# A change to a kernel

A Trainium2 kernel in Tile. Each change is traced through the code before it is run; then its result is given, and at the end why.

## The inputs

From the reference program:

~~~python
D_MODEL = 1024
BATCH = 1
SEQ = 1024
DEPTH = 1
CHUNK = 64
Q_BLOCK = 128
EPS = 1e-6
POOL_WIDTH = D_MODEL // 4
POOL_WINDOWS = (2, 4, 8, 16)
POOL_GROUPS = len(POOL_WINDOWS)
POOL_GROUP = POOL_WIDTH // POOL_GROUPS
GLA_WIDTH = D_MODEL // 4
GLA_HEADS = 4
GLA_HEAD_DIM = GLA_WIDTH // GLA_HEADS
GLA_GATE_RANK = 16
GLA_TAU = 16.0
FOX_WIDTH = D_MODEL - POOL_WIDTH - GLA_WIDTH
FOX_HEAD_DIM = 64
FOX_HEADS = FOX_WIDTH // FOX_HEAD_DIM
D_FF = ((-(-8 * D_MODEL // 3)) + 255) // 256 * 256
IN_SIZES = (POOL_WIDTH,
            GLA_WIDTH, GLA_WIDTH, GLA_WIDTH, GLA_WIDTH,
            GLA_GATE_RANK,
            FOX_WIDTH, FOX_WIDTH, FOX_WIDTH,
            FOX_HEADS)
IN_WIDTH = sum(IN_SIZES)
N_MIXERS = 3
PLE_DIM = 256
MLA_HEADS = 16
MLA_Q_LORA = 384
MLA_KV_LORA = 256
MLA_NOPE = 64
MLA_ROPE = 32
MLA_V = 64
MLA_WIDTH = MLA_HEADS * MLA_V
MLA_IN = MLA_Q_LORA + MLA_KV_LORA + MLA_ROPE + MLA_WIDTH
ROPE_THETA = 10000.0
CONV_WIDTH = 3
CONV_DIM = D_MODEL
def setup_inputs(seed=0):
    out = dict(first_inputs(seed))
    for name, value in second_inputs(seed + 1).items():
        if name != "x":
            out[name + "_2"] = value
    return out
def setup_inputs(seed=0):
    import zlib
    import numpy as np
    out = dict(_drawn_inputs(seed))
    spreads = {}
    factors = {'ln1': 3.611,
     'b_a': 4.171,
     'gla_gn': 8.0,
     'ln2': 4.472,
     'ln_f': 2.897,
     'norm_g_2': 8.0,
     'mla_q_norm_2': 8.0,
     'mla_kv_norm_2': 8.0,
     'p_2': 4.55,
     'ple_proj_2': 4.549,
     'ple_gate_2': 8.0}
    for name, (base, spread) in spreads.items():
        noise = np.random.default_rng([zlib.crc32(name.encode()), seed]).standard_normal(out[name].shape)
        drawn = base * np.exp(spread * noise) if base else spread * noise
        out[name] = __import__('jax').numpy.asarray(drawn.astype(out[name].dtype))
    for name, factor in factors.items():
        out[name] = (out[name] * factor).astype(out[name].dtype)
    return out
~~~

## The kernel

This version passes the check below. Parts that the changes do not touch are left out, as marked.

~~~python
from contextlib import ExitStack
import numpy as np
import concourse.bass as bass
import concourse.tile as tile
from concourse import mybir
from concourse.masks import make_identity
F32 = mybir.dt.float32
F32R = mybir.dt.float32r
I32 = mybir.dt.int32
AF = mybir.ActivationFunctionType
ALU = mybir.AluOpType
AX = mybir.AxisListType
PSUM = bass.MemoryType.PSUM
DRAM = bass.MemoryType.DRAM
P = 128
T = 1024
# ... lines 17 to 19 left out
SCALE = float(np.float32(96 ** -0.5))
def f(ap):
    return ap.bitcast(F32)
class K:
    def __init__(self, tc, I, out, dbg=None, upto=99):
        self.tc, self.nc, self.I, self.out, self.dbg = tc, tc.nc, I, out, dbg or {}
        self.upto = upto
    def pool(self, name, bufs=1, space=None, side=None):
        kw = {}
        if space is not None:
            kw["space"] = space
        else:
            if side:
                kw["side"] = side
        if space is not DRAM:
            kw["reuse_waits"] = "tile"
        return self.tc.tile_pool(name=name, bufs=bufs, **kw)
    def dump(self, name, ap, dst=None):
        if name in self.dbg:
            d = self.dbg[name]
            self.nc.sync.dma_start(d if dst is None else dst(d), ap)
    def split(self, hi, lo, src, scale=None):
        nc = self.nc
        if scale is None:
            nc.scalar.copy(hi, src)
            nc.vector.tensor_tensor(lo, src, f(hi), ALU.subtract)
        else:
            nc.scalar.activation(hi, src, AF.Copy, scale=scale)
            nc.vector.scalar_tensor_tensor(lo, src, scale, f(hi), ALU.mult, ALU.subtract)
    def mm3(self, ps, lh, ll, rh, rl, first, last):
        mm = self.nc.tensor.matmul
        mm(ps, lh, rh, start=first, stop=False)
        mm(ps, lh, rl, start=False, stop=False)
        mm(ps, ll, rh, start=False, stop=last)
    def rstd(self, x, width, junk, n=1, tag="n"):
        nc = self.nc
        ss = self.sm.tile([P, 1], F32, tag="ss", name="ss")
        r = self.sm.tile([P, 1], F32, tag="rr", name="rr")
        nc.scalar.activation(junk, x, AF.Square, accum_out=ss)
        nc.vector.tensor_scalar(ss, ss, 1.0 / width, EPS, ALU.mult, ALU.add)
        nc.gpsimd.tensor_tensor(r, ss, self.mhalf[:, 0:1], ALU.pow)
        return r
    def to_T(self, h, tb, hi, lo, pp, tag="tp"):
        nc = self.nc
        c, o = tb // 4, (tb % 4) * P
        for g in range(2):
            ps = pp.tile([P, 4, P], F32, tag=tag, name="tps")
            for k in range(4):
                nc.tensor.transpose(ps[:, k, :], h[:, (g * 4 + k) * P:(g * 4 + k + 1) * P], self.ident)
            self.split(hi[c][:, g * 4:g * 4 + 4, o:o + P], lo[c][:, g * 4:g * 4 + 4, o:o + P], ps)
    def t16(self):
        return [self.big.tile([P, 8, 512], F32R, tag="t16", name="t16") for _ in range(4)]
    def load_w(self, src, n, pool, hi_tag="whi", lo_tag="wlo", st_tag="wst", bufs=None):
        nc = self.nc
        st = self.stage.tile([P, 1024], F32, tag=st_tag, name="wst")
        nc.sync.dma_start(st[:, :n], src)
        hi = pool.tile([P, n], F32R, tag=hi_tag, name="whi")
        lo = pool.tile([P, n], F32R, tag=lo_tag, name="wlo")
        self.split(hi, lo, st[:, :n])
        return hi, lo
    def run(self):
        with ExitStack() as ctx:
            self.consts(ctx)
            if self.upto >= 0:
                self.phase0()
            if self.upto >= 1:
                self.fox()
            else:
                self.v_cm.__exit__(None, None, None)
            if self.upto >= 2:
                self.proj_o()
            if self.upto >= 3:
# ... lines 92 to 97 left out
    def consts(self, ctx):
        nc = self.nc
        I = self.I
# ... lines 101 to 103 left out
        self.sm = ctx.enter_context(self.pool("sm", bufs=4))
        self.open_big()
        self.stage = ctx.enter_context(self.pool("stage", bufs=2))
        self.ident = cp.tile([P, P], F32, tag="ident", name="ident")
        make_identity(nc, self.ident)
        self.identr = cp.tile([P, P], F32R, tag="identr", name="identr")
        nc.scalar.copy(self.identr, self.ident)
# ... lines 111 to 121 left out
        self.cmask = cp.tile([P, P], F32R, tag="cmask", name="cmask")
        cm = self.stage.tile([P, 1024], F32, tag="wst", name="cm")[:, :P]
        nc.sync.dma_start(cm, I["cmask"])
        nc.scalar.copy(self.cmask, cm)
# ... lines 126 to 129 left out
    def phase0(self):
        nc, I = self.nc, self.I
        dp = self.dp
        hT = self.t16()
        self.hi, self.lo = [hT[0], hT[2]], [hT[1], hT[3]]
        hi, lo = self.hi, self.lo
        self.qk_s = [[dp.tile([P, T], F32R, tag=f"qk{p}{j}", name=f"qk{p}{j}") for j in range(4)] for p in range(4)]
        self.aq_s = dp.tile([8, 4, T], F32R, tag="aq", name="aq")
        self.ak_s = dp.tile([8, 4, T], F32R, tag="ak", name="ak")
        self.mix_s = [[dp.tile([P, T], F32R, tag=f"mix{k}{j}", name=f"mix{k}{j}") for j in range(2)] for k in range(4)]
        self.v_cm = self.pool("fv")
        vp = self.v_cm.__enter__()
        self.V = vp.tile([P, 8, 8, P], F32R, tag="V", name="V")
        with ExitStack() as ctx:
            wp = ctx.enter_context(self.pool("w0", bufs=2))
# ... lines 145 to 150 left out
            with ExitStack() as c2:
# ... lines 152 to 154 left out
                for tb in range(8):
# ... lines 156 to 159 left out
                    nc.vector.scalar_tensor_tensor(h, x, r, g1, ALU.mult, ALU.mult)
                    self.to_T(h, tb, hi, lo, pt)
                for u in range(4):
                    whi = tw.tile([P, 8, 256], F32R, tag="twh", name="twh")
                    wlo = tw.tile([P, 8, 256], F32R, tag="twl", name="twl")
                    for hf in range(2):
                        st = self.stage.tile([P, 1024], F32, tag="wst", name="wst")
                        nc.sync.dma_start(st, I["win_m"][u, :, hf * 1024:(hf + 1) * 1024])
                        self.split(whi[:, hf * 4:hf * 4 + 4, :], wlo[:, hf * 4:hf * 4 + 4, :],
                                   st.rearrange("p (a b) -> p a b", b=256))
                    for tb in range(8):
                        c, o = tb // 4, (tb % 4) * P
                        ps = pm.tile([P, 512], F32, tag="mm", name="mm")
                        for kb in range(8):
                            self.mm3(ps[:, :256], hi[c][:, kb, o:o + P], lo[c][:, kb, o:o + P],
                                     whi[:, kb, :], wlo[:, kb, :], kb == 0, kb == 7)
# ... lines 176 to 179 left out
                        else:
                            h0 = (u - 2) * 4
                            pv = ps[:, :256].rearrange("p (a b) -> p a b", b=64)
                            self.split(self.V[:, tb, h0:h0 + 4, 0:64], self.V[:, tb, h0:h0 + 4, 64:128], pv)
            self.rope_tables()
            self.ple(pm)
            def proj(blk, m=P):
                whi, wlo = self.load_w(I["win_s"][blk], 1024, wp)
                whi = whi.rearrange("p (a b) -> p a b", b=P)
                wlo = wlo.rearrange("p (a b) -> p a b", b=P)
                for c in range(2):
                    ps = pm.tile([P, 512], F32, tag="mm", name="mm")
                    for kb in range(8):
                        self.mm3(ps[:m], whi[:, kb, :m], wlo[:, kb, :m], hi[c][:, kb, :], lo[c][:, kb, :],
                                 kb == 0, kb == 7)
                    yield c, ps
            ga = ctx.enter_context(self.pool("ga"))
            self.w_a_up = ga.tile([16, 256], F32, tag="w_a_up", name="w_a_up")
            nc.sync.dma_start(self.w_a_up, I["w_a_up"])
            self.gmask = ga.tile([P, P], I32, tag="gmask", name="gmask")
            nc.sync.dma_start(self.gmask, I["gmask"])
            alow = ga.tile([16, T], F32, tag="alow", name="alow")
            with self.pool("fg") as fg:
                ff = fg.tile([8, T], F32, tag="ff", name="ff")
                for c, ps in proj(0, 72):
                    nc.vector.tensor_copy(alow[:, c * 512:c * 512 + 512], ps[0:16, :])
                    nc.scalar.copy(ff[:, c * 512:c * 512 + 512], ps[64:72, :])
# ... lines 207 to 212 stand in the diff
                for b in range(2):
                    u = pl.tile([P, 16 + T], F32, tag="pu", name="pu")
                    nc.gpsimd.memset(u[:, 0:16], 0.0)
# ... lines 216 to 229 stand in the diff
        nc.scalar.activation(e, x, AF.Abs)
        nc.scalar.activation(e, e, AF.Exp, scale=-1.0)
        nc.scalar.activation(e, e, AF.Ln, bias=1.0)
        nc.vector.scalar_tensor_tensor(out, x, 0.0, e, ALU.min, ALU.subtract)
    def fox_gate(self, gl, ff):
        nc = self.nc
        e = gl.tile([8, T], F32, tag="ffe", name="ffe")
        F = gl.tile([8, T], F32, tag="ffF", name="ffF")
        nc.vector.tensor_scalar(ff, ff, self.b_f, None, ALU.add)
        self.log_sigmoid(ff, e, ff)
        nc.gpsimd.memset(e, 1.0)
        nc.vector.tensor_tensor_scan(F, e, ff, 0.0, ALU.mult, ALU.add)
        fh = gl.tile([8, T], F32R, tag="ffh", name="ffh")
        fl = gl.tile([8, T], F32R, tag="ffl", name="ffl")
        aq, ak = f(self.aq_s), f(self.ak_s)
        self.split(fh, fl, F)
        nc.sync.dma_start(aq[:, 0, :], f(fh))
        nc.sync.dma_start(aq[:, 1, :], f(fl))
# ... lines 248 to 251 left out
        nc.scalar.mul(nh, f(fh), -1.0)
        nc.scalar.mul(nl, f(fl), -1.0)
# ... lines 254 to 257 left out
    def gla(self, gl, proj, pm, pt, pg, alow, gv, sg):
# ... lines 259 to 267 left out
        S = [gl.tile([P, P], F32, tag=f"gS{i}", name=f"gS{i}") for i in range(3)]
        for t in S:
            nc.gpsimd.memset(t, 0.0)
        c16 = 1.0 / 16.0
        for b in range(2):
            q = gl.tile([P, T], F32, tag="gq", name="gq")
            k = gl.tile([P, T], F32, tag="gk", name="gk")
            for c, ps in proj(1 + 2 * b):
                nc.scalar.mul(q[:, c * 512:c * 512 + 512], ps, 0.125)
            for c, ps in proj(2 + 2 * b):
                nc.scalar.copy(k[:, c * 512:c * 512 + 512], ps)
            la = gl.tile([P, T], F32, tag="la", name="la")
            e = gl.tile([P, T], F32, tag="ge", name="ge")
            for c in range(2):
                ps = pm.tile([P, 512], F32, tag="mm", name="mm")
                nc.tensor.matmul(ps, self.w_a_up[:, b * P:(b + 1) * P], alow[:, c * 512:c * 512 + 512],
                                 start=True, stop=True)
                nc.vector.tensor_scalar(la[:, c * 512:c * 512 + 512], ps, self.b_a[:, b:b + 1], None, ALU.add)
            self.log_sigmoid(la, e, la)
            bc = gl.tile([P, T], F32, tag="bc", name="bc")
            nc.vector.tensor_tensor_scan(bc, smask, la, 0.0, ALU.mult, ALU.add)
# ... lines 289 to 291 left out
            nc.scalar.activation(dec, b3[:, :, 63], AF.Exp, scale=c16)
# ... lines 293 to 295 left out
            nc.scalar.activation(e, la, AF.Exp, scale=c16)
            nc.gpsimd.tensor_tensor(qi, q, e, ALU.mult)
            nc.scalar.activation(e, la, AF.Exp, scale=-c16)
            nc.gpsimd.tensor_tensor(ki, k, e, ALU.mult)
            nc.vector.tensor_tensor(d3, b3, b3[:, :, 63:64].to_broadcast([P, 16, 64]), ALU.subtract)
            nc.scalar.activation(e, la, AF.Exp, scale=-c16)
            nc.gpsimd.tensor_tensor(k, k, e, ALU.mult)
            nc.scalar.activation(e, bc, AF.Exp, scale=c16)
            nc.vector.tensor_tensor(q, q, e, ALU.mult)
            kt = gl.tile([P, 8, P], F32, tag="kt", name="kt")
            for g in range(2):
                ps = pt.tile([P, 4, P], F32, tag="tp", name="tps")
# ... lines 308 to 311 left out
            for tb in range(8):
                po = pg.tile([P, P], F32, tag="po", name="po")
                for hh in range(2):
# ... lines 315 to 320 left out
                    nc.tensor.matmul(po[:, hh * 64:hh * 64 + 64], at,
                                     gv[:, tb, b * P + hh * 64:b * P + hh * 64 + 64], start=(hh == 0), stop=False, skip_group_check=True)
                for n in range(2):
                    ch = tb * 2 + n
                    rt = slice(n * 64, n * 64 + 64)
                    if ch > 0:
                        nc.tensor.matmul(po[rt, :], q[:, ch * 64:ch * 64 + 64], S[ch % 3], start=False, stop=(n == 1),
                                         skip_group_check=True)
                    if ch < 15:
                        pk = pg.tile([P, P], F32, tag="pk", name="pk")
                        nc.tensor.matmul(pk, kt[rt, tb, :], gv[rt, tb, b * P:(b + 1) * P], start=True, stop=True)
                        for hh in range(2):
                            r = slice(hh * 64, hh * 64 + 64)
                            s0, s1 = S[ch % 3][r, r], S[(ch + 1) % 3][r, r]
                            if ch == 0:
                                nc.vector.tensor_copy(s1, pk[r, r])
                            else:
                                nc.vector.scalar_tensor_tensor(s1, s0, dec[r, ch:ch + 1], pk[r, r],
                                                               ALU.mult, ALU.add)
                nc.scalar.copy(o[:, tb, b * P:(b + 1) * P], po)
        gn = self.bcast(gl, "gla_gn", 256)
        mh = [gl.tile([P, T], F32R, tag=t, name="gmh") for t in ("la", "bc")]
        ml = [gl.tile([P, T], F32R, tag=t, name="gml") for t in ("ki", "qi")]
        for tb in range(8):
            sq = gl.tile([P, 256], F32, tag="gsq", name="gsq", bufs=2)
            ss = self.sm.tile([P, 4], F32, tag="gss", name="gss")
            rr = self.sm.tile([P, 4], F32, tag="grr", name="grr")
            ob = o[:, tb, :]
            nc.scalar.activation(sq, ob, AF.Square)
            nc.vector.tensor_reduce(ss, sq.rearrange("p (a b) -> p a b", b=64), axis=AX.X, op=ALU.add)
            nc.vector.tensor_scalar(ss, ss, 1.0 / 64, EPS, ALU.mult, ALU.add)
            nc.gpsimd.tensor_tensor(rr, ss, self.mhalf[:, 0:4], ALU.pow)
            o3 = ob.rearrange("p (a b) -> p a b", b=64)
            nc.vector.tensor_tensor(o3, o3, rr.rearrange("p (a b) -> p a b", b=1).to_broadcast([P, 4, 64]), ALU.mult)
            nc.vector.tensor_tensor(ob, ob, gn, ALU.mult)
            nc.vector.tensor_tensor(ob, ob, sg[:, tb, :], ALU.mult)
            ps = pt.tile([P, 4, P], F32, tag="tp", name="tps")
            for j in range(2):
                nc.tensor.transpose(ps[:, j, :], ob[:, j * P:(j + 1) * P], self.ident)
            for j in range(2):
                self.split(mh[j][:, tb * P:(tb + 1) * P], ml[j][:, tb * P:(tb + 1) * P], ps[:, j, :])
        for j in range(2):
            nc.sync.dma_start(f(self.mix_s[2 + j][0]), f(mh[j]))
            nc.sync.dma_start(f(self.mix_s[2 + j][1]), f(ml[j]))
    def pool_mix(self, gl, pm, b, u):
        nc = self.nc
        s = gl.tile([P, 16 + T], F32, tag="ps", name="ps")
        s2 = gl.tile([P, 16 + T], F32, tag="ps2", name="ps2")
        d = gl.tile([P, T], F32, tag="pd", name="pd")
        add = lambda o, a, c, w, r=slice(0, P): nc.gpsimd.tensor_tensor(o[r, 16:], a[r, 16:], c[r, 16 - w:16 - w + T], ALU.add)
        for t in (s, s2):
            nc.gpsimd.memset(t[:, 0:16], 0.0)
        hi2 = slice(64, P)
        add(s, u, u, 1)
        if b == 1:
            add(s2, s, s, 2)
            add(s, s2, s2, 4)
            add(s2, s, s, 8, hi2)
        else:
            add(s2, s, s, 2, hi2)
        nc.gpsimd.tensor_copy(s[hi2, 16:], s2[hi2, 16:])
        nc.vector.scalar_tensor_tensor(d, s[:, 16:], self.invw[:, b:b + 1], u[:, 16:], ALU.mult, ALU.subtract)
        nc.gpsimd.tensor_tensor(s[:, 16:32], s[:, 16:32], self.icnt[:, b, :], ALU.mult)
# ... lines 384 to 386 left out
        self.split(dh, dl, d)
        wh = gl.tile([P, P], F32R, tag="pwh", name="pwh")
        wl = gl.tile([P, P], F32R, tag="pwl", name="pwl")
        self.split(wh, wl, self.wpool[:, b, :])
        for c in range(2):
            cs = slice(c * 512, c * 512 + 512)
            ps = pm.tile([P, 512], F32, tag="mm", name="mm")
            self.mm3(ps, wh, wl, dh[:, cs], dl[:, cs], True, True)
            mh = gl.tile([P, 512], F32R, tag="pmh", name="pmh")
            ml = gl.tile([P, 512], F32R, tag="pml", name="pml")
# ... lines 397 to 434 stand in the diff
        nc.vector.reciprocal(rl, l.rearrange("p a b -> p (a b)"))
        ps = pp.tile([P, 4, P], F32, tag="tp", name="tps", bufs=2)
        nc.tensor.transpose(ps[:16, 0, :], rl, self.ident)
        rt = self.sm.tile([16, P], F32, tag="rt", name="rt", bufs=2)
        nc.scalar.copy(rt, ps[:16, 0, :])
        d = self.dp.tile([2, T], F32, tag=name, name=name)
        nc.sync.dma_start(d.rearrange("a (i p) -> (a i) p", p=P), rt)
        rb = ap.tile([P, T], F32, tag="rb", name="rb", bufs=1)
        for a in range(2):
            nc.sync.dma_start(rb[a * 64:(a + 1) * 64, :], d[a:a + 1, :].to_broadcast([64, T]))
        return rb
    def fox(self):
# ... lines 447 to 489 stand in the diff
            self.dump("mixl", f(self.ml[c]).rearrange("p a b -> p (a b)"), lambda d: d[c])
    def norm_T(self, x, g, pool, tb, hi, lo, pp, keep=None):
        nc = self.nc
        h = pool.tile([P, D], F32, tag="h", name="h", bufs=1) if keep is None else keep
        if keep is None:
            r = self.rstd(x, D, h)
        else:
            j = pool.tile([P, D], F32, tag="h", name="h", bufs=1)
            r = self.rstd(x, D, j)
        if g is None:
            nc.vector.tensor_scalar(h, x, r, None, ALU.mult)
        else:
            nc.vector.scalar_tensor_tensor(h, x, r, g, ALU.mult, ALU.mult)
        if hi is not None:
            self.to_T(h, tb, hi, lo, pp)
    def token_major(self, pm, lh, ll, wh, wl, tb, sl, ks):
        c, o = tb // 4, (tb % 4) * P
        ps = pm.tile([P, 512], F32, tag="mm", name="mm")
# ... lines 508 to 511 left out
    def proj_o(self):
        nc, I = self.nc, self.I
# ... lines 514 to 519 left out
        with self.pool("wo", bufs=8) as wp:
            w = [self.load_w(I["w_o"][k], D, wp) for k in range(8)]
# ... lines 522 to 526 left out
            for tb in range(8):
                for e in range(2):
                    sl = slice(e * 512, e * 512 + 512)
                    ps = self.token_major(self.pm, self.mh, self.ml, wh, wl, tb, sl, range(8))
                    x = self.x1[tb][:, sl]
                    nc.vector.tensor_tensor(x, x, ps, ALU.add)
                if tb % 4 == 3:
                    h2 = [self.big.tile([P, 8, 512], F32R, tag="t16", name="t16") for _ in range(2)]
                    if tb == 3:
                        self.h2h, self.h2l = [h2[0]], [h2[1]]
                    else:
                        self.h2h.append(h2[0])
                        self.h2l.append(h2[1])
# ... lines 540 to 545 left out
    def mlp(self):
        nc, I = self.nc, self.I
        hi, lo, pm = self.h2h, self.h2l, self.pm
        groups = [range(g, min(g + 4, 22)) for g in range(0, 22, 4)]
        with ExitStack() as ctx:
            wp = ctx.enter_context(self.pool("wg", bufs=2))
            wd = ctx.enter_context(self.pool("wd", bufs=4))
            ap = ctx.enter_context(self.pool("aT", bufs=4))
            tp = ctx.enter_context(self.pool("mt", bufs=2))
            for gi, fs in enumerate(groups):
                ah, al, dh, dl = {}, {}, {}, {}
                for fb in fs:
# ... lines 558 to 560 left out
                    for j in range(2):
                        whi, wlo = self.load_w(I["w_gu"][2 * fb + j], 1024, wp)
                        whi = whi.rearrange("p (a b) -> p a b", b=P)
                        wlo = wlo.rearrange("p (a b) -> p a b", b=P)
                        for c in range(2):
                            cs = slice(c * 512, c * 512 + 512)
                            ps = pm.tile([P, 512], F32, tag="mm", name="mm")
# ... lines 568 to 582 left out
                        ps = pm.tile([P, 512], F32, tag="mm", name="mm")
# ... lines 584 to 603 left out
    def rope_tables(self):
        nc, I, dp = self.nc, self.I, self.dp
        self.cs_s = [dp.tile([16, T], F32, tag=f"cs{j}", name=f"cs{j}") for j in range(2)]
        self.ck = [self.cp.tile([P, 8, 16], F32, tag=f"ck{j}", name=f"ck{j}") for j in range(2)]
        self.qr_s = dp.tile([2, 16, 40, T], F32R, tag="qr", name="qr")
# ... lines 609 to 613 left out
        V = nc.vector
        with self.pool("rope") as rp:
# ... lines 616 to 620 left out
            ang, k, kh, kl = t("rang"), t("rk"), t("rkh"), t("rkl")
# ... lines 622 to 647 left out
        nc, I = self.nc, self.I
# ... lines 649 to 656 left out
                    ps = pm.tile([P, 512], F32, tag="mm", name="mm")
# ... lines 658 to 663 left out
    def mla(self):
        nc, I = self.nc, self.I
        ctx = self.ctx3 = ExitStack()
        hi, lo = self.h3h, self.h3l
# ... lines 668 to 670 left out
        Kh = [cq.tile([104, T], F32R, tag=f"Kh{i}", name=f"Kh{i}") for i in range(2)]
        Kl = [cq.tile([96, T], F32R, tag=f"Kl{i}", name=f"Kl{i}") for i in range(2)]
        with ExitStack() as c2:
            pm = c2.enter_context(self.pool("pm3", bufs=5, space=PSUM))
            pt = c2.enter_context(self.pool("pt3", bufs=3, space=PSUM))
            with self.pool("uw", bufs=2) as up:
# ... lines 677 to 681 left out
                        st = self.stage.tile([P, 1024], F32, tag="wst", name="wst")
# ... lines 683 to 694 left out
                for tb in range(8):
# ... lines 696 to 698 left out
                        ps = pm.tile([P, 512], F32, tag="mm", name="mm")
# ... lines 700 to 704 left out
                    for a, b, g in ((0, 384, gq), (384, 640, gk)):
                        r = self.rstd(u_[:, a:b], b - a, j[:, a:b])
                        nc.vector.scalar_tensor_tensor(j[:, a:b], u_[:, a:b], r, g, ALU.mult, ALU.mult)
                    nc.gpsimd.tensor_copy(kr[:, tb, :], u_[:, 640:672])
                    for k0, n in ((0, 3), (3, 2)):
                        ps = pt.tile([P, 4, P], F32, tag="tp", name="tps")
                        for k in range(n):
                            nc.tensor.transpose(ps[:, k, :], j[:, (k0 + k) * P:(k0 + k + 1) * P], self.ident)
                        ts = slice(tb * P, tb * P + P)
                        self.split(cqh[:, k0:k0 + n, ts], cql[:, k0:k0 + n, ts], ps[:, :n, :])
# ... lines 715 to 718 left out
                V = nc.vector
                for o_, a, b, op in ((kx[:, :, 0:16], ct, st_, ALU.subtract), (kx[:, :, 16:32], st_, ct, ALU.add)):
                    V.tensor_tensor(o_, x1, a, ALU.mult)
                    V.tensor_tensor(ky, x2, b, ALU.mult)
                    V.tensor_tensor(o_, o_, ky, op)
                for c in range(2):
                    ps = pt.tile([P, 4, P], F32, tag="tp", name="tps")
                    for k in range(4):
                        nc.tensor.transpose(ps[:32, k, :], kx[:, c * 4 + k, :], self.ident)
                    cs = slice(c * 512, c * 512 + 512)
                    pv = ps[:32].rearrange("p a b -> p (a b)")
                    for i in range(2):
                        self.split(Kh[i][64:96, cs], Kl[i][64:96, cs], pv)
            zp = ctx.enter_context(self.pool("zs"))
            self.zs = [zp.tile([P, T], F32, tag=f"zs{i}", name=f"zs{i}") for i in range(8)]
            with self.pool("zw", bufs=2) as wp:
                for p in range(8):
                    whi, wlo = self.load_w(I["mla_z"][p], 1024, wp)
                    whi = whi.rearrange("p (a b) -> p a b", b=P)
                    wlo = wlo.rearrange("p (a b) -> p a b", b=P)
                    for c in range(2):
                        ps = pm.tile([P, 512], F32, tag="mm", name="mm")
                        for kb in range(8):
                            self.mm3(ps, whi[:, kb, :], wlo[:, kb, :], hi[c][:, kb, :], lo[c][:, kb, :],
                                     kb == 0, kb == 7)
                        nc.scalar.activation(self.zs[p][:, c * 512:c * 512 + 512], ps, AF.Silu)
        self.big_cm.close()
        def lat(pm, w, k0, n, c, m=P):
            ps = pm.tile([P, 512], F32, tag="mm", name="mm", bufs=1)
            cs = slice(c * 512, c * 512 + 512)
            whi, wlo = w
            for k in range(n):
                ks = slice(k * P, k * P + P)
                self.mm3(ps, whi[:, ks], wlo[:, ks], cqh[:, k0 + k, cs], cql[:, k0 + k, cs], k == 0, k == n - 1)
            return ps
        with ExitStack() as c2:
            wp = c2.enter_context(self.pool("lw", bufs=2))
            pp = c2.enter_context(self.pool("lps", space=PSUM))
            with self.pool("qrp", bufs=2) as rp:
# ... lines 758 to 762 left out
                for g in range(2):
                    w1 = self.load_w(I["w_q_r"][2 * g], 384, wp, "wqh", "wql")
                    w2 = self.load_w(I["w_q_r"][2 * g + 1], 384, wp, "wqh", "wql")
                    for c in range(2):
                        cs = slice(c * 512, c * 512 + 512)
# ... lines 768 to 770 left out
                        ps = lat(pp, w1, 0, 3, c)
                        nc.vector.tensor_tensor(a1, ps, ct[:, cs], ALU.mult)
                        nc.vector.tensor_tensor(b1, ps, st[:, cs], ALU.mult)
                        ps = lat(pp, w2, 0, 3, c)
                        nc.vector.tensor_tensor(a2, ps, st[:, cs], ALU.mult)
                        nc.vector.tensor_tensor(b2, ps, ct[:, cs], ALU.mult)
                        nc.gpsimd.tensor_tensor(a1, a1, a2, ALU.subtract)
                        nc.gpsimd.tensor_tensor(b1, b1, b2, ALU.add)
                        for r0, x in ((0, a1), (16, b1)):
                            th = rp.tile([P, 512], F32R, tag="rh", name="rh")
# ... lines 781 to 791 stand in the diff
                    for tb in range(8):
                        ts = slice(tb * P, tb * P + P)
                        ps = pp.tile([P, 512], F32, tag="mm", name="mm", bufs=1)
                        for k in range(2):
                            ks = slice(k * 256, k * 256 + 256)
                            self.mm3(ps[:, :256], cqh[:, 3 + k, ts], cql[:, 3 + k, ts], vh[:, ks], vl[:, ks],
# ... lines 798 to 803 stand in the diff
                Ql = [ap.tile([96, T], F32R, tag="Ql", name="Ql") for _ in range(2)]
                for hh in range(2):
                    nc.sync.dma_start(f(Qh[hh])[64:104, :], f(self.qr_s)[0, 2 * p + hh])
                    nc.sync.dma_start(f(Ql[hh])[64:96, :], f(self.qr_s)[1, 2 * p + hh, 0:32])
                for c in range(2):
                    cs = slice(c * 512, c * 512 + 512)
                    for w, k0, n, H, L, sc in ((wq, 0, 3, Qh, Ql, SCALE), (wk, 3, 2, Kh, Kl, None)):
                        ps = lat(pp, w, k0, n, c)
                        th = ap.tile([P, 512], F32R, tag="th", name="th", bufs=1)
                        tl = ap.tile([P, 512], F32R, tag="tl", name="tl", bufs=1)
                        self.split(th, tl, ps, sc)
                        for hh in range(2):
                            r = slice(hh * 64, hh * 64 + 64)
                            nc.sync.dma_start(f(H[hh])[0:64, cs], f(th)[r])
# ... lines 818 to 838 stand in the diff
        o = self.t16()
        oh, ol = [o[0], o[2]], [o[1], o[3]]
        for p in range(8):
            for c in range(2):
                self.split(oh[c][:, p, :], ol[c][:, p, :], self.zs[p][:, c * 512:c * 512 + 512])
        self.ctx3.close()
        with ExitStack() as ctx:
            xp = ctx.enter_context(self.pool("x4"))
            hp = ctx.enter_context(self.pool("hp4", bufs=2))
            wp = ctx.enter_context(self.pool("w4", bufs=9))
# ... lines 849 to 851 left out
            w = [self.load_w(I["w_out"][k], D, wp) for k in range(8)]
# ... lines 853 to 855 left out
            hh, hl = [], []
            for tb in range(8):
                for e in range(2):
                    sl = slice(e * 512, e * 512 + 512)
                    ps = self.token_major(pm, oh, ol, wh, wl, tb, sl, range(8))
                    x = x4[tb][:, sl]
                    nc.vector.tensor_tensor(x, x, ps, ALU.add)
                if tb % 4 == 3 and self.upto > 5:
                    hh.append(self.big.tile([P, 8, 512], F32R, tag="t16", name="t16"))
                    hl.append(self.big.tile([P, 8, 512], F32R, tag="t16", name="t16"))
                    for t in range(tb - 3, tb + 1):
                        self.norm_T(x4[t], None, hp, t, hh, hl, pt)
# ... lines 868 to 870 left out
            else:
                w = [self.load_w(I["ple_gate"][k], D, wp) for k in range(8)]
                wh, wl = [a[0] for a in w], [a[1] for a in w]
                gf = self.bcast(hp, "final_norm", D, "gain")
                for tb in range(8):
                    pl = hp.tile([P, D], F32, tag="pl", name="pl")
                    nc.sync.dma_start(pl, self.ple_s[tb])
                    for e in range(2):
                        sl = slice(e * 512, e * 512 + 512)
                        ps = self.token_major(pm, hh, hl, wh, wl, tb, sl, range(8))
                        g = hp.tile([P, 512], F32, tag="g", name="g")
                        nc.scalar.activation(g, ps, AF.Sigmoid)
                        nc.vector.tensor_tensor(g, g, pl[:, sl], ALU.mult)
                        nc.vector.tensor_tensor(x4[tb][:, sl], x4[tb][:, sl], g, ALU.add)
# ... lines 885 to 893 left out
def prep(inputs):
# ... lines 895 to 920 left out
    wp = np.zeros((P, 2, P), np.float32)
# ... lines 922 to 941 left out
    wq, wkv = g["mla_w_q_b_2"][0], g["mla_w_kv_b_2"][0]
# ... lines 943 to 963 left out
def kernel(**inputs):
# ... lines 965 to 967 left out
    arrays, I = {}, {}
    for name, a in prep(inputs).items():
        arrays[f"in_{name}_dram"] = a
        I[name] = nc.dram_tensor(f"in_{name}_dram", a.shape, mybir.dt.from_np(a.dtype), kind="ExternalInput").ap()
# ... lines 972 to 976 left out
~~~

## The check

Each version is built for the chip and then run in the instruction-level simulator with its race detector on. The run must end, and the outputs must be finite and agree with the reference within bounds. A version can fail by a data race, a semaphore race, a deadlock, NaN or inf, wrong values, a read of memory that it has not written, or a refusal by the build. The simulator fills memory that was never written with NaN and refuses most reads of bytes that still belong to an earlier tile. Tile gives a tile its slot at its first write; tiles of one tag take their slots in the order in which the code first writes them, while other ready work may be reordered; a deadlock over slots is found when the kernel is built.

## Change 1, to the kernel above

~~~diff
--- before.py
+++ after.py
@@ -207,6 +207,14 @@
                 self.fox_gate(fg, ff)
             with self.pool("gl") as gl:
                 self.gla(gl, proj, pm, pt, pg, alow, gv, sg)
+            for p in range(4):
+                for j in range(2):
+                    for c, ps in proj(7 + 2 * p + j):
+                        th = wp.tile([P, 512], F32R, tag="fh", name="fh")
+                        tl = wp.tile([P, 512], F32R, tag="fl", name="fl")
+                        self.split(th, tl, ps, 0.125 if j == 0 else None)
+                        nc.sync.dma_start(f(self.qk_s[p][2 * j])[:, c * 512:c * 512 + 512], f(th))
+                        nc.sync.dma_start(f(self.qk_s[p][2 * j + 1])[:, c * 512:c * 512 + 512], f(tl))
             with self.pool("pl") as pl:
                 self.wpool = pl.tile([P, 2, P], F32, tag="wpool", name="wpool")
                 nc.sync.dma_start(self.wpool, I["wpool"])
@@ -216,14 +224,6 @@
                     for c, ps in proj(5 + b):
                         nc.vector.tensor_copy(u[:, 16 + c * 512:16 + c * 512 + 512], ps)
                     self.pool_mix(pl, pm, b, u)
-            for p in range(4):
-                for j in range(2):
-                    for c, ps in proj(7 + 2 * p + j):
-                        th = wp.tile([P, 512], F32R, tag="fh", name="fh")
-                        tl = wp.tile([P, 512], F32R, tag="fl", name="fl")
-                        self.split(th, tl, ps, 0.125 if j == 0 else None)
-                        nc.sync.dma_start(f(self.qk_s[p][2 * j])[:, c * 512:c * 512 + 512], f(th))
-                        nc.sync.dma_start(f(self.qk_s[p][2 * j + 1])[:, c * 512:c * 512 + 512], f(tl))
         self.dump("V", f(self.V).rearrange("p a b c -> p (a b c)"))
     def log_sigmoid(self, x, e, out):
         nc = self.nc
@@ -397,38 +397,70 @@
             self.split(mh, ml, ps, self.pool_scale[:, b:b + 1])
             nc.sync.dma_start(f(self.mix_s[b][0])[:, cs], f(mh))
             nc.sync.dma_start(f(self.mix_s[b][1])[:, cs], f(ml))
-    def attend(self, ap, pp, qk, V, og, r0, l):
-        nc = self.nc
-        for g in range(4):
-            nu = (2 * g + 2 + 3) // 4
-            th = [ap.tile([P, 4, 256], F32R, tag="pth", name="pth") for _ in range(nu)]
-            tl = [ap.tile([P, 4, 256], F32R, tag="ptl", name="ptl") for _ in range(nu)]
-            for ii in range(2):
-                i = 2 * g + ii
-                n = (i + 1) * P
-                S = pp.tile([P, 1024], F32, tag="S", name="S", bufs=2)
-                qk(i, S)
-                m = self.sm.tile([P, 1], F32, tag="m", name="m")
-                nc.vector.tensor_reduce(m, S[:, :n], axis=AX.X, op=ALU.max, negate=True)
-                Pt = ap.tile([P, 1024], F32, tag="P", name="P")
-                nc.scalar.activation(Pt[:, :n], S[:, :n], AF.Exp, bias=m, accum_out=l[:, i:i + 1])
-                for u in range((i + 4) // 4):
-                    js = range(4 * u, min(4 * u + 4, i + 1))
-                    ps = pp.tile([P, 4, P], F32, tag="tp", name="tps", bufs=2)
-                    for j in js:
-                        nc.tensor.transpose(ps[:, j - 4 * u, :], Pt[:, j * P:(j + 1) * P], self.ident)
-                    w = len(js)
-                    self.split(th[u][:, :w, ii * P:(ii + 1) * P], tl[u][:, :w, ii * P:(ii + 1) * P], ps[:, :w, :])
+    def attend(self, ap, pp, heads, npt, lead=1):
+        nc = self.nc
+        H = {}
+        def head(h):
+            if h < len(heads) and h not in H:
+                H[h] = heads[h]()
+            return H.get(h)
+        tiles, probs = {}, {}
+        def logits(h, i):
+            qk, V, og, r0, l, done = head(h)
+            n = (i + 1) * P
+            o = P if i == 4 else 0
+            S = pp.tile([P, 1024], F32, tag="S", name="S", bufs=2)
+            qk(i, S, o)
+            m = self.sm.tile([P, 1], F32, tag="m", name="m")
+            nc.vector.tensor_reduce(m, S[:, o:o + n], axis=AX.X, op=ALU.max, negate=True)
+            Pt = ap.tile([P, 1024], F32, tag="P", name="P")
+            nc.scalar.activation(Pt[:, :n], S[:, o:o + n], AF.Exp, bias=m, accum_out=l[:, i:i + 1])
+            probs[h, i] = Pt
+            if i == 3:
+                head(h + 1)
+        def turn(h, i):
+            g, ii = i // 2, i % 2
+            if ii == 0:
+                nu = (2 * g + 5) // 4
+                tiles[h, g] = [(ap.tile([P, 4, 256], F32R, tag="pth", name="pth", bufs=npt),
+                                ap.tile([P, 4, 256], F32R, tag="ptl", name="ptl", bufs=npt)) for _ in range(nu)]
+            Pt = probs.pop((h, i))
+            for u in range((i + 4) // 4):
+                js = range(4 * u, min(4 * u + 4, i + 1))
+                ps = pp.tile([P, 4, P], F32, tag="tp", name="tps", bufs=2)
+                for j in js:
+                    nc.tensor.transpose(ps[:, j - 4 * u, :], Pt[:, j * P:(j + 1) * P], self.ident)
+                w = len(js)
+                th, tl = tiles[h, g][u]
+                self.split(th[:, :w, ii * P:(ii + 1) * P], tl[:, :w, ii * P:(ii + 1) * P], ps[:, :w, :])
+        def values(h, g):
+            qk, V, og, r0, l, done = H[h]
+            t_ = tiles.pop((h, g))
             O = pp.tile([P, 256], F32, tag="O", name="O", bufs=1)
             last = 2 * g + 1
             for j in range(last + 1):
                 c = slice(P, 256) if j == last else slice(0, 256)
                 v = V(j)
-                nc.tensor.matmul(O[:, c], v, th[j // 4][:, j % 4, c], start=(j == 0), stop=False)
-                nc.tensor.matmul(O[:, c], v, tl[j // 4][:, j % 4, c], start=False, stop=(j == last))
+                th, tl = t_[j // 4]
+                nc.tensor.matmul(O[:, c], v, th[:, j % 4, c], start=(j == 0), stop=False)
+                nc.tensor.matmul(O[:, c], v, tl[:, j % 4, c], start=False, stop=(j == last))
             t = ap.tile([64, 256], F32, tag="ot", name="ot")
             nc.scalar.copy(t, O[64:P, :])
             nc.vector.tensor_tensor(og[r0:r0 + 64, g * 256:(g + 1) * 256], O[0:64, :], t, ALU.add)
+            if g == 3 and done is not None:
+                done()
+        units = [(h, i) for h in range(len(heads)) for i in range(8)]
+        for n in range(len(units) + 2 * lead):
+            if n < len(units):
+                logits(*units[n])
+            if 0 <= n - lead < len(units):
+                turn(*units[n - lead])
+            if 0 <= n - 2 * lead < len(units):
+                h, i = units[n - 2 * lead]
+                if i % 2:
+                    values(h, i // 2)
+    def spans(self, n, o):
+        return [(0, min(n, 512 - o))] + ([(512 - o, n)] if n > 512 - o else [])
     def recip_rows(self, ap, pp, l, name):
         nc = self.nc
         rl = self.sm.tile([P, 16], F32, tag="rl", name="rl")
@@ -447,43 +479,52 @@
         nc = self.nc
         mx = self.t16()
         self.mh, self.ml = [mx[0], mx[2]], [mx[1], mx[3]]
-        for k in range(4):
-            for c in range(2):
-                nc.sync.dma_start(f(self.mh[c])[:, k, :], f(self.mix_s[k][0])[:, c * 512:c * 512 + 512])
-                nc.sync.dma_start(f(self.ml[c])[:, k, :], f(self.mix_s[k][1])[:, c * 512:c * 512 + 512])
+        def mixes():
+            for k in range(4):
+                for c in range(2):
+                    nc.sync.dma_start(f(self.mh[c])[:, k, :], f(self.mix_s[k][0])[:, c * 512:c * 512 + 512])
+                    nc.sync.dma_start(f(self.ml[c])[:, k, :], f(self.mix_s[k][1])[:, c * 512:c * 512 + 512])
         with ExitStack() as ctx:
             ap = ctx.enter_context(self.pool("fa", bufs=2))
             pp = ctx.enter_context(self.pool("fps", space=PSUM))
-            for p in range(4):
-                og = ap.tile([P, T], F32, tag="og", name="og")
-                l = self.sm.tile([P, 2, 8], F32, tag="l", name="l", bufs=2)
+            pairs = {}
+            def head(h):
+                p, hh = h // 2, h % 2
+                if hh == 0:
+                    pairs[p] = (ap.tile([P, T], F32, tag="og", name="og"),
+                                self.sm.tile([P, 2, 8], F32, tag="l", name="l", bufs=2))
+                og, l = pairs[p]
                 qh_s, ql_s, kh_s, kl_s = [f(t) for t in self.qk_s[p]]
-                for hh in range(2):
-                    h = 2 * p + hh
-                    r = slice(hh * 64, hh * 64 + 64)
-                    Q1 = ap.tile([P, T], F32R, tag="Q1", name="Q1")
-                    K1 = ap.tile([P, T], F32R, tag="K1", name="K1")
-                    Q2 = ap.tile([68, T], F32R, tag="Q2", name="Q2")
-                    K2 = ap.tile([68, T], F32R, tag="K2", name="K2")
-                    for dst, src in ((Q1[0:64], qh_s[r]), (Q1[64:P], qh_s[r]), (K1[0:64], kh_s[r]),
-                                     (K1[64:P], kl_s[r]), (Q2[0:64], ql_s[r]), (K2[0:64], kh_s[r]),
-                                     (Q2[64:68], f(self.aq_s)[h]), (K2[64:68], f(self.ak_s)[h])):
-                        nc.sync.dma_start(f(dst), src)
-                    def qk(i, S):
-                        n = (i + 1) * P
-                        qs = slice(i * P, n)
-                        for c0 in range(0, n, 512):
-                            cs = slice(c0, min(n, c0 + 512))
-                            diag = n <= c0 + 512
-                            nc.tensor.matmul(S[:, cs], Q1[:, qs], K1[:, cs], start=True, stop=False)
-                            nc.tensor.matmul(S[:, cs], Q2[:, qs], K2[:, cs], start=False, stop=not diag)
-                            if diag:
-                                nc.tensor.matmul(S[:, i * P:n], self.identr, self.cmask, start=False, stop=True)
-                    self.attend(ap, pp, qk, lambda j: self.V[:, j, h, :], og, hh * 64, l[:, hh, :])
-                rb = self.recip_rows(ap, pp, l, f"frl{p}")
-                nc.gpsimd.tensor_tensor(og, og, rb, ALU.mult)
-                for c in range(2):
-                    self.split(self.mh[c][:, 4 + p, :], self.ml[c][:, 4 + p, :], og[:, c * 512:c * 512 + 512])
+                r = slice(hh * 64, hh * 64 + 64)
+                Q1 = ap.tile([P, T], F32R, tag="Q1", name="Q1")
+                K1 = ap.tile([P, T], F32R, tag="K1", name="K1")
+                Q2 = ap.tile([68, T], F32R, tag="Q2", name="Q2")
+                K2 = ap.tile([68, T], F32R, tag="K2", name="K2")
+                for dst, src in ((Q1[0:64], qh_s[r]), (Q1[64:P], qh_s[r]), (K1[0:64], kh_s[r]),
+                                 (K1[64:P], kl_s[r]), (Q2[0:64], ql_s[r]), (K2[0:64], kh_s[r]),
+                                 (Q2[64:68], f(self.aq_s)[h]), (K2[64:68], f(self.ak_s)[h])):
+                    nc.sync.dma_start(f(dst), src)
+                def qk(i, S, o):
+                    n = (i + 1) * P
+                    qs = slice(i * P, n)
+                    for a, b in self.spans(n, o):
+                        diag = b == n
+                        nc.tensor.matmul(S[:, o + a:o + b], Q1[:, qs], K1[:, a:b], start=True, stop=False)
+                        nc.tensor.matmul(S[:, o + a:o + b], Q2[:, qs], K2[:, a:b], start=False, stop=not diag)
+                        if diag:
+                            nc.tensor.matmul(S[:, o + i * P:o + n], self.identr, self.cmask, start=False, stop=True)
+                def done():
+                    rb = self.recip_rows(ap, pp, l, f"frl{p}")
+                    nc.gpsimd.tensor_tensor(og, og, rb, ALU.mult)
+                    for c in range(2):
+                        self.split(self.mh[c][:, 4 + p, :], self.ml[c][:, 4 + p, :], og[:, c * 512:c * 512 + 512])
+                return qk, (lambda j: self.V[:, j, h, :]), og, hh * 64, l[:, hh, :], done if hh else None
+            def first(h):
+                r = head(h)
+                if h == 1:
+                    mixes()
+                return r
+            self.attend(ap, pp, [(lambda h=h: first(h)) for h in range(8)], 3)
         self.v_cm.__exit__(None, None, None)
         for c in range(2):
             self.dump("mixh", f(self.mh[c]).rearrange("p a b -> p (a b)"), lambda d: d[c])
@@ -781,11 +822,10 @@
                             tl = rp.tile([P, 512], F32R, tag="rl", name="rl")
                             self.split(th, tl, x)
                             for j, y in ((0, th), (1, tl)):
-                                for h in range(8):
-                                    nc.sync.dma_start(f(self.qr_s)[j, g * 8 + h, r0:r0 + 16, cs],
-                                                      f(y)[h * 16:h * 16 + 16, :])
+                                nc.sync.dma_start(f(self.qr_s)[j, g * 8:g * 8 + 8, r0:r0 + 16, cs], f(y))
             ap = c2.enter_context(self.pool("la", bufs=2))
-            for p in range(8):
+            pairs = {}
+            def pair(p):
                 if p % 2 == 0:
                     vh, vl = self.load_w(I["w_v"][p // 2], 512, wp, "wvh", "wvl")
                     Vt = ap.tile([P, 8, 4, P], F32R, tag="Vt", name="Vt")
@@ -798,6 +838,7 @@
                                      k == 0, k == 1)
                         pv = ps[:, :256].rearrange("p (a b) -> p a b", b=64)
                         self.split(Vt[:, tb, :, 0:64], Vt[:, tb, :, 64:P], pv)
+                    pairs["V"] = Vt
                 wq = self.load_w(I["w_q_n"][p], 384, wp, "wqh", "wql")
                 wk = self.load_w(I["w_k"][p], 256, wp, "wkh", "wkl")
                 Qh = [ap.tile([104, T], F32R, tag="Qh", name="Qh") for _ in range(2)]
@@ -818,21 +859,26 @@
                             nc.sync.dma_start(f(L[hh])[0:64, cs], f(tl)[r])
                 og = ap.tile([P, T], F32, tag="og", name="og", bufs=1)
                 l = self.sm.tile([P, 2, 8], F32, tag="l", name="l", bufs=2)
-                for hh in range(2):
-                    h4 = (2 * p + hh) % 4
-                    def qk(i, S):
-                        n = (i + 1) * P
-                        qs = slice(i * P, n)
-                        for c0 in range(0, n, 512):
-                            cs = slice(c0, min(n, c0 + 512))
-                            mm = nc.tensor.matmul
-                            mm(S[:, cs], Qh[hh][:, qs], Kh[hh][:, cs], start=True, stop=False)
-                            mm(S[:, cs], Qh[hh][:96, qs], Kl[hh][:, cs], start=False, stop=False)
-                            mm(S[:, cs], Ql[hh][:, qs], Kh[hh][:96, cs], start=False, stop=True)
-                    self.attend(ap, pp, qk, lambda j: Vt[:, j, h4, :], og, hh * 64, l[:, hh, :])
-                rb = self.recip_rows(ap, pp, l, f"mrl{p}")
-                nc.gpsimd.tensor_tensor(og, og, rb, ALU.mult)
-                nc.gpsimd.tensor_tensor(self.zs[p], self.zs[p], og, ALU.mult)
+                pairs[p] = Qh, Ql, pairs["V"], og, l
+            def head(h):
+                p, hh = h // 2, h % 2
+                if hh == 0:
+                    pair(p)
+                Qh, Ql, Vt, og, l = pairs[p]
+                def qk(i, S, o):
+                    n = (i + 1) * P
+                    qs = slice(i * P, n)
+                    for a, b in self.spans(n, o):
+                        mm, So = nc.tensor.matmul, S[:, o + a:o + b]
+                        mm(So, Qh[hh][:, qs], Kh[hh][:, a:b], start=True, stop=False)
+                        mm(So, Qh[hh][:96, qs], Kl[hh][:, a:b], start=False, stop=False)
+                        mm(So, Ql[hh][:, qs], Kh[hh][:96, a:b], start=False, stop=True)
+                def done():
+                    rb = self.recip_rows(ap, pp, l, f"mrl{p}")
+                    nc.gpsimd.tensor_tensor(og, og, rb, ALU.mult)
+                    nc.gpsimd.tensor_tensor(self.zs[p], self.zs[p], og, ALU.mult)
+                return qk, (lambda j: Vt[:, j, h % 4, :]), og, hh * 64, l[:, hh, :], done if hh else None
+            self.attend(ap, pp, [(lambda h=h: head(h)) for h in range(16)], 2)
     def tail(self):
         nc, I = self.nc, self.I
         self.open_big()
~~~

### Trace

**Step 1. Hunks in order.**
- phase0: the qk projection loop (blocks 7 to 14, tags "fh"/"fl" in `wp`, writes to `qk_s`) moves ahead of the "pl" pool.
- `attend`: rewritten as a pipeline over all heads (logits at n, turn at n-1, values at n-2). It alters tags "S", "P", "pth"/"ptl" (bufs=npt), "tp" and "O", and adds offset `o` for i == 4.
- `spans`: new helper that cuts columns.
- `fox`: `head(h)` builds a head lazily; the mix loads move into `mixes()`.
- rope queries: eight DMAs become one with destination `[j, g*8:g*8+8, r0:r0+16, cs]`.
- mla: `pair(p)` runs from `head(h)`; the tags "Vt", "Qh", "Ql", "th", "tl", "og" and the shared `Kh`/`Kl` are touched; npt is 2.

**Step 2. The phase0 move.** Does any moved line read something made in the "pl" block? It uses `proj`, `wp`, `pm` and `qk_s`, all made earlier. `hi` and `lo` are only read. Nothing in `pool_mix` writes `qk_s`; it writes `mix_s[b]`. The move is a reordering of independent work.

**Step 3. Columns of S.** `o = P if i == 4 else 0`, with S of 1024 fp32 spanning two 2 KiB banks.
- i=0: n=128, spans [(0,128)].
- i=3: n=512, [(0,512)].
- i=4: n=640, o=128, [(0,384),(384,640)], which are S columns 128:512 and 512:768. Each matmul stays in one bank.
- i=7: [(0,512),(512,1024)].

The mask at i=4 goes to S[:, 640:768], inside the second group, whose start covered columns 512:768. The reduce and Exp read `S[:, o:o + n]` = 128:768, all written. These indices hold.

**Step 4. PSUM count.** S takes 2×2 banks, tp 2 and O 1, which is 7 in fox; mla adds "mm" with bufs=1, which is 8. That fits.

**Step 5. "P" and "pth" in the pipeline.** `Pt` has two slots: logits(n) writes one while turn(n-1) reads the other. Slot n+1 needs turn(n-1), already emitted.

For "pth", `nu` is 1, 1, 2, 2. Turn(6) opens two tiles for g=3 before values(g=2) is emitted, so four tiles are wanted against 3 slots (fox) or 2 (mla). Does that lock? The blocked split waits for values(g=2). Those matmuls need only V, g=2's tiles and the single O slot, and none of them depends on the blocked split. The two tp slots held by turn(6) are not needed by values. Other ready work may be moved ahead, so this resolves.

**Step 6. fox heads.** `head(h+1)` is called at `i == 3`. For h=0 it loads head 1 into the second slots of Q1, K1, Q2, K2. For h=1 it loads head 2, whose slots wait on head 0's logits, all emitted by then. `p`, `og` and `l` are locals of each call, so `done` keeps its own pair. `mixes()` writes k = 0..3 of `mh`/`ml`, while `done` writes 4+p. In fox every per-head operand comes from a rotating tag, so a prefetch cannot overwrite live data. The added "pth"/"ptl" slots cost 2 × 4 KiB per partition; the total cannot be formed because the const and big lines are left out.

**Step 7. The rope DMA.** The source is f(y) [128, 512] and the destination [8, 16, 512]. Row 16h+r goes to head h, row r, the same map as `f(y)[h * 16:h * 16 + 16, :]`. The element counts agree. The source's partitions stay in dim 0, and the later-dim steps are on the DRAM side. Whether the builder accepts differing ranks is not shown by the printed lines; the Trainium skill does not say.

**Step 8. mla: when does pair(p+1) run?** `logits(h, 3)` ends with `head(h + 1)`. At h=0 this is head 1, hh=1, so no pair. At h=1 it is head 2, hh=0, so `pair(1)` is emitted. At that point logits(1, 4) to logits(1, 7) have not been emitted.

What does `pair(1)` write? In the loop over `(wq, 0, 3, Qh, Ql, SCALE), (wk, 3, 2, Kh, Kl, None)`, the line `nc.sync.dma_start(f(H[hh])[0:64, cs], f(th)[r])` runs with H = `Kh`. `Kh` and `Kl` are made once, `for i in range(2)`, and indexed by hh with no copy per pair. So Kh[1] and Kl[1] rows 0:64 receive pair 1's keys in code order before logits(1, 4..7) read `Kh[hh][:, a:b]` with hh=1. By dependence, those logits must use the new keys, which would make rows 512 to 1023 of head 1 wrong. The same happens at h=3, 5, ... 13.

**Step 9. Does the schedule get that far?** The slots for Qh come from pool "la" with bufs=2, two tiles per pair. Pair 0 holds slots a (head 0) and b (head 1).
- Pair 1's Qh[0] takes a after logits(0, 7), which is fine.
- Pair 1's Qh[1] needs b, released only after the last reader of pair 0's Qh[1], logits(1, 7).
- logits(1, 4..7) read Kh[1] columns from 0 on, so they wait for pair 1's `wk` DMA into Kh[1] at c=0.
- That DMA reads the `th` of the `wk` trip. `th` has `bufs=1`; its previous tile is the `wq` trip's, read by the DMA into pair 1's Qh[1][0:64].
- That DMA cannot go before pair 1's Qh[1] has its slot, b.

The chain closes: Qh[1] slot → logits(1, 4..7) → new Kh[1] → second `th` → DMA into Qh[1]. Could reordering escape it? "th" tiles are first written in code order, so the `wk` tile cannot pass the `wq` tile; the Kh[1] edge is a true write-then-read edge in code order; Qh has no third slot. Every edge is forced. Ql and `tl` form the same ring through Kl[1].

**Step 10. The remaining mla tiles.** `Vt` is looked up per pair through `pairs["V"]` and has two slots; pair 2's tile takes the free one. `og` has bufs=1; pair 1's first write comes in head 2's values, after `done` of pair 0 in code. Neither adds a fault.

**Step 11. Weighing.** The ring in step 9 is certain on every schedule and is found when slots are assigned during the build, so the wrong keys of step 8 would never be computed. A refusal of the rank-3 against rank-2 DMA, or for space, is a lesser possibility. The forecast is a deadlock over slots at pair 1 of mla.

Verdict before the run: it deadlocks (chance of passing: 3 in 100).

### Result

The version deadlocked.

~~~text
DeadlockException: Deadlock detected!
Tile whi_13050 (needed by I-13052, InstTensorCopy from kernel.py::44) is waiting for a slot of tag 'wqh' of pool 'lw' (bufs=2); all of that tag's slots are held by whi_11905, whi_12517.
Tile wst_13581 (needed by I-13582, InstDMACopy from kernel.py::75) is waiting for a slot of tag 'wst' (without tag= or offset=, a tile's tag is its name) of pool 'stage' (bufs=2); all of that tag's slots are held by wst_13048, wst_13054.
Tile whi_13056 (needed by I-13058, InstTensorCopy from kernel.py::44) is waiting for a slot of tag 'wkh' of pool 'lw' (bufs=2); all of that tag's slots are held by whi_11911, whi_12523.
Tile Qh_11916 (needed by I-11921, InstDMACopy from kernel.py::847) is waiting for a slot of tag 'Qh' (without tag= or offset=, a tile's tag is its name) of pool 'la' (bufs=2); all of that tag's slots are held by Qh_11569, Qh_11915.
Tile Ql_11918 (needed by I-11922, InstDMACopy from kernel.py::848) is waiting for a slot of tag 'Ql' (without tag= or offset=, a tile's tag is its name) of pool 'la' (bufs=2); all of that tag's slots are held by Ql_11571, Ql_11917.
Tile mm_11956 (needed by I-11957, InstMatmult from kernel.py::51) is waiting for a slot of tag 'mm' (without tag= or offset=, a tile's tag is its name) of pool 'lps' (bufs=1); all of that tag's slots are held by mm_11941.
Tile th_11948 (needed by I-11950, InstTensorCopy from kernel.py::44) is waiting for a slot of tag 'th' (without tag= or offset=, a tile's tag is its name) of pool 'la' (bufs=1); all of that tag's slots are held by th_11933.
If the tiles on a line above must be live at the same time, raise bufs= for their tag or give some of them another tag.
  line 1019, in kernel: with tile.TileContext(nc) as tc:
~~~

## Trying a fix

Step 9's ring: Qh_11916 waits on slots held by Qh_11569 (pair 0, head 1) and Qh_11915 (pair 1, head 0), and th_11948 waits on th_11933. The repair must emit an mla pair's Kh/Kl writes after the previous head's logits at i == 7, leaving fox's call at 3.

~~~diff
--- before.py
+++ after.py
@@ -398,5 +398,5 @@
             nc.sync.dma_start(f(self.mix_s[b][0])[:, cs], f(mh))
             nc.sync.dma_start(f(self.mix_s[b][1])[:, cs], f(ml))
-    def attend(self, ap, pp, heads, npt, lead=1):
+    def attend(self, ap, pp, heads, npt, lead=1, at=3):
         nc = self.nc
         H = {}
@@ -417,5 +417,5 @@
             nc.scalar.activation(Pt[:, :n], S[:, o:o + n], AF.Exp, bias=m, accum_out=l[:, i:i + 1])
             probs[h, i] = Pt
-            if i == 3:
+            if i == at:
                 head(h + 1)
         def turn(h, i):
@@ -879,5 +879,5 @@
                     nc.gpsimd.tensor_tensor(self.zs[p], self.zs[p], og, ALU.mult)
                 return qk, (lambda j: Vt[:, j, h % 4, :]), og, hh * 64, l[:, hh, :], done if hh else None
-            self.attend(ap, pp, [(lambda h=h: head(h)) for h in range(16)], 2)
+            self.attend(ap, pp, [(lambda h=h: head(h)) for h in range(16)], 2, at=7)
     def tail(self):
         nc, I = self.nc, self.I
~~~

With at=7, all readers of the old Qh[1], Kh and Kl precede pair(p + 1) in code, so slot waits point backwards and logits use their own keys. No tile or slot count changes. The remaining risks were hidden until now: two "pth" slots under the four that turn wants, one "og" slot requested before the old pair's last writes, and the rank-3 rope DMA's values. Each resolves on paper, so a pass is likely. Chance of passing: 86 in 100.

The patched version passed the check.

The run confirms the ring gone, with right values in the simulator; the patched version was not run on a chip. The patch cures the fault. It gives up mla's early call at `i == 3`, later than needed for the weights, `Vt` and `lat` products; the pipeline and fox's prefetch stay.

"The repair must emit" overstates: a second `Kh`/`Kl` set per pair would also break the ring, space permitting. "the four that turn wants" is wrong: turn opens two, and g=2 holds two. The single "og" slot is not requested before the old pair's last writes either: `pair(p + 1)` calls for the tile early, but the slot is asked for at the first write, in the next pair's first values, which come after `done` in code.

## Why change 1 failed

Three rules of Tile's decide it: slots of one tag go in first-write order, as the check states, a slot passes on only after its tile's last use, and a read follows the writes before it in code. Before the change, the loop over `p` attended both heads of a pair, through i=7, before the next pair wrote a Qh, a Ql or a row of `Kh`/`Kl`. Each such slot or row was therefore free of readers still to come.

On a chip. The build stops while the instructions are being ordered, so no program exists and nothing reaches a chip.

The trace in hindsight. Step 9 decided it. The `mm` wait, which it does not name, follows from the blocked split.

Step 8's second fault is real in code order. The patched version lacks it, since logits(1, 7) now comes before `pair(1)` in code. The wrong values themselves were not run.

The passing run closes step 7's rank doubt and, for the patched version, step 6's space doubt, as no tile or slot count changed. It also agrees with step 5, with npt still 2 in mla, and with step 10's reading of the single `og` slot. Step 2's claim about `pool_mix` rested partly on left-out lines.

To carry over. When a loop becomes a pipeline that prefetches the next unit, check at the prefetch point which tiles the current unit has still to read. Check both those written in place and those whose tag has no spare slot, and whether a staging tag whose slots can all be held by blocked copies joins the waits into a ring. A single slot is not needed for that: with two "th" slots the `wq` tiles of c=0 and c=1 would hold both, and the `wk` tile of c=1, which logits(1, 4) also needs, would still wait.
